# Hybrid trunk layer with latent attention, gated convolution and chunked recurrence

A Trainium2 kernel in Tile, and a series of changes to it. Each change is traced through the code, then its result is given.

Most weight stripes are loaded over the sync queue into `w32` tiles, scaled by a power of two taken from their sum of squares, and split into fp16 high and low parts. For each 128-column block, TensorE accumulates three products (high·high, high·low, low·high) in PSUM, and ScalarE or VectorE evacuates the result with the inverse scale. Scales are built as integers in the exponent field of a float: `half_exponent` halves the exponent of the sum, and the result is read through an F32 view. Side jobs are queued with `at` and traced by `catch_up` between stripes, while `band` sets priorities and `behind` adds same-engine ordering edges to instructions stored in `queued`. Data dependencies and slot reuse are tracked by Tile, which generates all semaphores.

## The inputs

The reference program's inputs, by name, type and shape:

~~~text
x: float32 [1, 512, 2048]
meta_tokens: float32 [16, 2048]
norm_gain: float32 [2, 2048]
final_norm_gain: float32 [2048]
rel_bias_table: float32 [32, 8]
w_in_even: float32 [1, 2048, 6480]
conv_w: float32 [1, 31, 1024]
conv_b: float32 [1, 1024]
conv_ln_gain: float32 [1, 1024]
conv_ln_bias: float32 [1, 1024]
kv_norm_gain: float32 [1, 256]
w_uk: float32 [1, 8, 256, 128]
w_uv: float32 [1, 8, 256, 128]
w_out_even: float32 [1, 2048, 2048]
w_in_odd: float32 [1, 2048, 8192]
lb_logits: float32 [2, 2048]
rec_norm_gain: float32 [1, 2048]
w_out_odd: float32 [1, 2048, 2048]
~~~

## The kernel

This version passes the check below. Parts that the changes do not touch are left out, as marked.

~~~python
import math
from contextlib import ExitStack
import numpy as np
import concourse.bass as bass
import concourse.bass_isa as bass_isa
import concourse.tile as tile
from concourse import mybir
from concourse._compat import with_exitstack
F32 = mybir.dt.float32
F32R = mybir.dt.float32r
F16 = mybir.dt.float16
U8 = mybir.dt.uint8
I32 = mybir.dt.int32
BF16 = mybir.dt.bfloat16
AF = mybir.ActivationFunctionType
OP = mybir.AluOpType
AX = mybir.AxisListType.X
SEQ = 512
NM = 16
T = SEQ + NM
HT = T // 2
D = 2048
KT = D // 128
HB = 8
NB = 4
TOPK = 128
CW = 31
NEG = -1e30
TAKEN = -3e38
BIG = 3e38
EPS = 1e-6
LN_EPS = 1e-5
BL = 1056
BOFF = 527
LEVELS = (1, 2, 4, 8, 16, 32, 64)
KS, QS = 2.0 ** 14, 1.0
EROLE = {"gt": "em", "gb": "em", "qh": "em", "rstd": "em", "u": "em",
# ... lines 38 to 41 left out
EVEN = "g0 s0 g1 s1 g2 s2 s3 s4 s5 s6 s7 k0 k1 k2 k3 g3 g4 h0 h1 h2 g5 h3 g6 h4 g7 h5 n0 h6 h7".split()
STAGE = ([([128, T], "z", 8)] * 8 + [([128, T], "Kh", 3)] * 3 + [([128, 5, 128], "Vt", 3)] * 3
         + [([128, T], "L", 5)] * 2)
V_G0, V_G1, V_GF = 0, 16, 32
V_CW = 48
V_CB = V_CW + 8 * CW
V_LG = V_CB + 8
V_LB = V_LG + 8
V_KV = V_LB + 8
V_LL0 = V_KV + 2
V_LL1 = V_LL0 + 16
V_RG = V_LL1 + 16
NV = V_RG + 16
S_KW, S_QI, S_C, S_GLU, S_GQ, S_GA = 0, 3, 1, 11, 27, 43
S_OE = 51
S_FQV = 67
S_G = S_FQV + 48
S_OO = S_G + 16
NS = S_OO + 16
@with_exitstack
def trunk_kernel(ctx: ExitStack, tc: tile.TileContext, x: bass.AP, w: bass.AP, wukv: bass.AP,
# ... lines 63 to 65 left out
    V, S, G, P, Q = nc.vector, nc.scalar, nc.gpsimd, nc.tensor, nc.sync
    def band(level):
        return tc.high_priority(level * 1000000)
    WGT, EVAC, SIDE, CONV = 5, 4, 3, 2
    consts = ctx.enter_context(tc.tile_pool(name="consts", bufs=1, side="left"))
    wpool = ctx.enter_context(tc.tile_pool(name="wpool", bufs=3, side="left"))
    main_ps = ctx.enter_context(tc.tile_pool(name="main_ps", bufs=3, space=bass.MemoryType.PSUM))
    side_ps = ctx.enter_context(tc.tile_pool(name="side_ps", bufs=3, space=bass.MemoryType.PSUM))
    dram = ctx.enter_context(tc.tile_pool(name="dram", bufs=1, space=bass.MemoryType.DRAM))
    def cst(shape, dt, name):
        return consts.tile(shape, dt, name=name, bufs=1)
    def ps1():
        return side_ps.tile([128, 512], F32, name="s1", bufs=4)
    def pso():
        return side_ps.tile([128, 512], F32, name="po", bufs=1)
# ... lines 81 to 89 left out
    def ones_of(val, name):
        t = cst([128, 128], F32, name)
        V.memset(t, val)
        return t
# ... lines 94 to 104 left out
    warm_in = wpool.tile([128, 1024], F16, name="wl", bufs=5)[:, :512]
    V.memset(warm_in, 1.0)
    warm = main_ps.tile([128, 512], F32, name="mps", bufs=3)
    for n in [512] * 10 + [264, 264, 512] * 6:
        P.matmul(warm[:, :n], warm_in[:, :128], warm_in[:, :n], start=True, stop=True)
    bandc.__exit__(None, None, None)
    def col(c):
        return vec[:, c:c + 1]
    EXP = float(2 ** 23)
    queued = {}
    def all_sum(out, src, op=None):
        queued["G"] = G.partition_all_reduce(out, src, channels=128, reduce_op=op or bass_isa.ReduceOp.add)
    def half_exponent(u, total):
        V.tensor_scalar(u, total.bitcast(I32), 24, 23, op0=OP.logical_shift_right, op1=OP.logical_shift_left)
    def scale_from(total, name, pool=consts):
        u = pool.tile([128, 1], I32, name=name + "u", bufs=1)
        half_exponent(u, total)
        sc = pool.tile([128, 1], I32, name=name + "s", bufs=1)
        V.tensor_scalar(sc, u, -1.0, 204 * EXP, op0=OP.mult, op1=OP.add)
        back = pool.tile([128, 1], F32, name=name + "b", bufs=1)
        V.tensor_scalar(back, u, 1.0, -27 * EXP, op0=OP.mult, op1=OP.add)
        return sc.bitcast(F32), back
# ... lines 127 to 145 left out
    def load_raw(s, pieces=1):
        w32 = wpool.tile([128, 2048], F32, name="w32", bufs=3)
        n = 2048 // pieces
        for i in range(pieces):
            queued["Q"] = Q.dma_start(w32[:, i * n:(i + 1) * n], w[s, :, i * n:(i + 1) * n])
        return w32
    def square_sum(src, ss):
        junk = wpool.tile([128, 2048], BF16, name="junk", bufs=1)
        S.activation(junk[:, :src.shape[-1]], src, AF.Square, accum_out=ss)
    def scales(total, back):
        u = wpool.tile([128, 1], I32, name="u", bufs=4)
        half_exponent(u, total)
        sc = wpool.tile([128, 1], I32, name="sc", bufs=4)
        V.tensor_scalar(sc, u, -1.0, 204 * EXP, op0=OP.mult, op1=OP.add)
        inv = wpool.tile([128, 1], I32, name="inv", bufs=4)
        V.tensor_scalar(inv, u, back, None, op0=OP.add)
        return sc.bitcast(F32), inv.bitcast(F32)
    def split_weights(src, sc):
        hi = wpool.tile([128, 1024], F16, name="wh", bufs=5)
        lo = wpool.tile([128, 1024], F16, name="wl", bufs=5)
        queued["S"] = S.activation(hi, src, AF.Identity, scale=sc)
        V.scalar_tensor_tensor(lo, src, sc, hi, op0=OP.mult, op1=OP.subtract)
        return hi, lo
    def behind(name):
        return tc.issue_after(queued[name].ins) if name in queued else ExitStack()
    def load(s, back, keep=None, known=None, early="S"):
        w32 = load_raw(s)
        if known is None:
            ss = wpool.tile([128, 1], F32, name="ss", bufs=4)
            with behind("S"), behind(early):
                square_sum(w32, ss)
            total = wpool.tile([128, 1], F32, name="tot", bufs=4) if keep is None else keep
            all_sum(total, ss)
            known = scales(total, back)
        sc, inv = known
        halves = [split_weights(w32[:, 1024 * n:1024 * (n + 1)], sc) for n in range(2)]
        return [h[0] for h in halves], [h[1] for h in halves], inv
    flow, clock, tasks = [], [0.0], []
    def at(us, job):
        tasks.append((us, len(tasks), job))
    def catch_up(last=False):
        tasks.sort(key=lambda v: v[:2])
        while tasks and (last or tasks[0][0] < clock[0]):
            us, _, job = tasks.pop(0)
            after = next((i for t, i in flow if t >= us), None)
            with tc.issue_after(after.ins) if after is not None else ExitStack():
                job()
            tasks.sort(key=lambda v: v[:2])
    def bank():
        return main_ps.tile([128, 512], F32, name="mps", bufs=3)
    def columns(wide):
        return (slice(0, HT), slice(HT, T)) if wide else (slice(NM, T),)
    def stripe(s, X, back, wide=True, order=(0, 1), ring=None, keep=None, known=None, early="S"):
        catch_up()
        cols = columns(wide)
        ring = [r or bank for r in ring or (None, None)]
        parts = [(r(), sl) for r, sl in zip(ring, cols)]
        parts = [(p[:, :sl.stop - sl.start], sl) for p, sl in parts]
        with band(WGT), behind("V"):
            hi, lo, inv = load(s, back, keep, known, early)
        queued.pop("V", None)
        for n, half in enumerate(order):
            for o, sl in parts:
                for k in range(8):
                    kt = half * 8 + k
                    xh, xl = X[kt]
                    ws = slice(k * 128, k * 128 + 128)
                    if xh.shape[-1] == SEQ:
                        sl = slice(0, SEQ)
                    P.matmul(o, hi[half][:, ws], xh[:, sl], start=n == 0 and k == 0, stop=False)
                    P.matmul(o, hi[half][:, ws], xl[:, sl], start=False, stop=False)
                    mm = P.matmul(o, lo[half][:, ws], xh[:, sl], start=False, stop=n == 1 and k == 7)
                    clock[0] += 3 * o.shape[-1] / 2350
                    flow.append((clock[0], mm))
        return parts, inv
    def raw_stripes(X, gain, todo):
        jobs = []
        for w32, m, ring in todo:
            ring = [r or bank for r in ring]
            parts = [(r(), sl) for r, sl in zip(ring, columns(True))]
            jobs.append((w32, m, [(p[:, :sl.stop - sl.start], sl) for p, sl in parts]))
            with band(WGT):
                for n in range(2):
                    v = w32[:, 1024 * n:1024 * (n + 1)].rearrange("p (k m) -> p k m", m=128)[:, :, :m]
                    V.tensor_tensor(v, v, vec[:, gain + 8 * n:gain + 8 * n + 8, None].to_broadcast([128, 8, m]),
                                    op=OP.mult)
        for k in range(KT):
            for w32, m, parts in jobs:
                for o, sl in parts:
                    queued["P"] = P.matmul(o[:m], w32[:, k * 128:k * 128 + m], X[k][:, sl],
                                           start=k == 0, stop=k == KT - 1)
        return [parts for w32, m, parts in jobs]
    def put(dst, parts, inv):
        o = T - dst.shape[-1]
        for p, sl in parts:
            S.activation(dst[:, sl.start - o:sl.stop - o], p[:dst.shape[0]], AF.Identity, scale=inv)
    def evac(dst, parts, rstd):
        o = T - dst.shape[-1]
        for p, sl in parts:
            V.tensor_tensor(dst[:, sl.start - o:sl.stop - o], p[:dst.shape[0]], rstd[:dst.shape[0], sl],
                            op=OP.mult)
    def split_rounded(pool, src):
        xh = pool.tile([128, T], F32R, name="ch", bufs=2)
        xl = pool.tile([128, T], F32R, name="cl", bufs=2)
        S.activation(xh, src, AF.Identity)
        V.tensor_tensor(xl, src, xh.bitcast(F32), op=OP.subtract)
        return xh, xl
    def split(pair, src, scale):
        xh, xl = pair[:, 0, :], pair[:, 1, :]
        queued["A"] = S.activation(xh, src, AF.Identity, scale=scale)
        V.scalar_tensor_tensor(xl, src, scale, xh, op0=OP.mult, op1=OP.subtract)
        return xh, xl
    def mean_bcast(ones, src, tmp, n=T, ring=(None, None)):
        pieces = []
        step = HT if n == T else n
        for o in range(0, n, step):
            p = (ring[len(pieces)] or ps1)()
            for j, s in enumerate(src):
                P.matmul(p[:, :step], ones, s[:, o:o + step], start=j == 0, stop=j == len(src) - 1)
            pieces.append((p[:, :step], slice(o, o + step)))
        return pieces
    def rstd_from(pieces, dst, eps, tmp=None):
        for p, sl in pieces:
            S.activation(dst[:, sl], p, AF.Ln, bias=eps)
            done = S.activation(dst[:, sl], dst[:, sl], AF.Exp, scale=-0.5)
            if tmp is not None:
                t = tmp[:, sl]
                S.activation(t, dst[:, sl], AF.Square)
                V.scalar_tensor_tensor(t, p, eps, t, op0=OP.add, op1=OP.mult)
                S.activation(t, t, AF.Identity, scale=-0.5, bias=c15)
                V.tensor_tensor(dst[:, sl], dst[:, sl], t, op=OP.mult)
        return done
    bdram = dram.tile([HB, 16, BL], F32, name="bdram")
    mbd = dram.tile([HB, 128, T], F32, name="mbd")
    h1d = dram.tile([KT, 128, T], F32, name="h1d")
    osum = [[dram.tile([128, 1024], F32, name=f"os{p}{i}") for i in range(4)] for p in range(7)]
    esum = [[dram.tile([128, 1024], F32, name=f"es{p}{i}") for i in range(4)] for p in range(8)]
    def sum_steps(sa, sb, d, first=0):
        k1, k2 = slice(first, first + 1024), slice(1024 - first, 2048 - first)
        a1, a2, b1, b2 = w[sa, :, k1], w[sa, :, k2], w[sb, :, k1], w[sb, :, k2]
        return [[(d[0], b1, 0), (d[2], a1, 0)], [(d[0], b2, 1), (d[2], b1, 1)], [(d[1], d[0], 0)],
                [(d[1], a1, 1)], [(d[3], d[1], 0)], [(d[3], a2, 1)]]
    def waves(first, sums, at=0):
        steps = [sum_steps(first + 2 * p, first + 2 * p + 1, d, at) for p, d in enumerate(sums)]
        return [t for h in range(len(sums) + 5) for p in range(len(sums)) if 0 <= h - p < 6 for t in steps[p][h - p]]
    def send(todo, n, name="G"):
        with band(CONV), behind(name):
            for _ in range(min(n, len(todo))):
                dst, src, add = todo.pop(0)
                G.dma_start(dst, src, accum_op=OP.add if add else OP.bypass)
    xp = ctx.enter_context(tc.tile_pool(name="xp", bufs=KT, side="left"))
    r1 = tc.tile_pool(name="r1", bufs=2, side="left")
    E = r1.__enter__()
    ev = ExitStack()
    epools = {"es": E, "ek": E}
    def et(shape, dt, name, bufs):
        return epools[EROLE.get(name, "es")].tile(shape, dt, name=name, bufs=bufs)
    for role in ("ec", "ei", "em"):
        epools[role] = ev.enter_context(tc.tile_pool(name=role, bufs=2, side="right"))
    def wide(dt=F32):
        return E.tile([128, 2 * T], dt, name="pa", bufs=4)
    X0 = []
    xin = []
    wc = []
    with band(WGT + 1):
        for k in range(KT):
            shape, name, bufs = STAGE[k]
# ... lines 313 to 319 left out
            if k in (3, 10):
                wc.append(load_raw(S_C + k // 10))
            xin.append(hin)
    sums = []
    with band(EVAC):
        for k in range(KT):
            if k in {0:("acc",2),6:("acc",2),11:("L",5)}:
                acc0 = et([128, T], F32, *{0:("acc",2),6:("acc",2),11:("L",5)}[k])
                sums.append(acc0)
                S.activation(acc0, xin[k], AF.Square)
            else:
                sq = et([128, T], F32, "sq", 3)
                S.activation(sq, xin[k], AF.Square)
                V.tensor_tensor(acc0, acc0, sq, op=OP.add)
    rstd0 = et([128, T], F32, "rstd", 1)
    with band(EVAC):
        queued["S"] = rstd_from(mean_bcast(ones_d, sums, None, ring=(pso, ps1)), rstd0, eps_r)
    with band(WGT):
        for k in range(KT):
            t = et([128, T], F32, "sq", 3)
            V.tensor_tensor(t, xin[k], rstd0, op=OP.mult)
            X0.append(split(xp.tile([128, 2, T], F16, name="x", bufs=KT), t, gains[:, 0, k:k + 1]))
        queued["X0"] = queued["A"]
    def bias_rows(h, q0, nq, s0, ns):
        return bass.AP(tensor=bdram.tensor,
                       offset=bdram.offset + h * 16 * BL + s0 - q0 + BOFF,
                       ap=[[BL - 8, nq // 8], [-1, 8], [1, ns]])
    def wk(t):
        return NM + 128 * (t + 1)
    kw = et([128, T], F32, "qh", 2)
    ps, cps = raw_stripes(xin, V_G0, [(wkw, 80, (None, None)), (wc[0], 128, (ps1, ps1))])
    cps = [cps] + raw_stripes(xin, V_G0, [(wc[1], 128, (None, ps1))])
# ... lines 352 to 354 left out
    with band(SIDE):
        p = ps1()
        with behind("P"):
          for t in range(NB):
            P.transpose(p[:, t * NM:(t + 1) * NM], kw[64:80, NM + 128 * t:NM + 128 * (t + 1)],
# ... lines 360 to 364 left out
        kih = epools["ei"].tile([128, T], F32R, name="kih", bufs=1)
        kil = epools["ei"].tile([128, T], F32R, name="kil", bufs=1)
        S.activation(kih, ki, AF.Identity)
        V.tensor_tensor(kil[:64], ki[:64], kih[:64].bitcast(F32), op=OP.subtract)
        V.tensor_tensor(kil[64:], ki[64:], ki[64:], op=OP.subtract)
    back0 = xscale[0][1]
    half0 = cst([128, 1], F32, "half0")
    V.tensor_scalar(half0, back0, -EXP, None, op0=OP.add)
    cn = []
    csq = []
    for j in range(2):
        c = et([128, T], F32, "gb", 2)
        with band(EVAC):
            evac(c, cps[j], rstd0)
        with band(SIDE):
            sq = et([128, T], F32, "sq", 3)
            S.activation(sq, c, AF.Square)
        cn.append(c)
        csq.append(sq)
    with band(SIDE):
        mf = et([128, T], F32, "z", 8)
        G.dma_start(mf[:, :len(LEVELS) * 64], lmask)
# ... lines 387 to 391 left out
        for o in range(0, BL, 352):
            oh = et([128, T], F32, "z", 8)
            G.dma_start(oh[:32, :352], onehot[:, o:o + 352])
            brow = et([128, T], F32, "z", 8)
            p = ps1()
            P.matmul(p[:HB, :352], rt, oh[:32, :352], start=True, stop=True)
            S.activation(brow[:HB, :352], p[:HB, :352], AF.Copy)
            G.dma_start(bdram[:, :, o:o + 352], brow[:HB, None, :352].to_broadcast([HB, 16, 352]))
    CX = []
    def latent():
        with band(EVAC):
            rc = et([128, T], F32, "acc", 2)
            pieces = mean_bcast(ones_c, csq, None)
            with behind("T"):
                ready = S.preload_act_table_set("natural_log_exp_and_others")
            with tc.issue_after(ready.ins):
                rstd_from(pieces, rc, eps_r, et([128, T], F32, "sq", 3))
        with band(SIDE):
            for j in range(2):
                V.scalar_tensor_tensor(cn[j], cn[j], col(V_KV + j), rc, op0=OP.mult, op1=OP.mult)
                CX.append(split_rounded(E, cn[j]))
    at(6.0, latent)
    blocks = [(0, NM)] + [(NM + 128 * b, 128) for b in range(NB)]
    def keys_values(pr):
        with band(WGT):
            w32 = wpool.tile([128, 2048], F32, name="w32", bufs=3)[:, :1024]
            Q.dma_start(w32, wukv[pr])
            hi = E.tile([128, 1024], F32R, name="uh", bufs=1)
            lo = E.tile([128, 1024], F32R, name="ul", bufs=1)
            S.activation(hi, w32, AF.Copy)
            V.tensor_tensor(lo, w32, hi.bitcast(F32), op=OP.subtract)
            ss = wpool.tile([128, 1], F32, name="ss", bufs=4)
            square_sum(w32[:, 512:], ss)
            all_sum(stat[:, 2, pr:pr + 1], ss)
        Ks = []
        for hh in range(2):
            Kh = et([128, T], F32, "Kh", 3)
            for half in range(2):
                sl = slice(half * HT, half * HT + HT)
                p = ps1()
                n = 0
                for k in range(2):
                    ws = slice((2 * hh + k) * 128, (2 * hh + k + 1) * 128)
                    for a, b in ((hi, 0), (hi, 1), (lo, 0)):
                        P.matmul(p[:, :HT], a[:, ws], CX[k][b][:, sl], start=n == 0, stop=n == 5)
                        n += 1
                S.activation(Kh[:, sl], p[:, :HT], AF.Copy, scale=128.0 ** -0.5)
            Ks.append(Kh)
        Vs = [et([128, 5, 128], F32, "Vt", 3) for _ in range(2)]
        for Vh in Vs:
            G.memset(Vh[:, 0, :], 0.0)
        for i, (s0, ns) in enumerate(blocks):
            p = ps1()
            n = 0
            for k in range(2):
                ws = slice(512 + k * 256, 512 + (k + 1) * 256)
                for a, b in ((hi, 0), (hi, 1), (lo, 0)):
                    P.matmul(p[:ns, :256], CX[k][b][:, s0:s0 + ns], a[:, ws], start=n == 0, stop=n == 5)
                    n += 1
            for hh in range(2):
                S.activation(Vs[hh][:ns, i, :], p[:ns, hh * 128:(hh + 1) * 128], AF.Copy)
        return Ks, Vs
    M = []
# ... lines 455 to 460 left out
    def scores(j):
        ps, inv = stripe(S_QI + j, X0, back0, wide=False, early="X0" if j == 0 else "S")
        catch_up()
        qab = E.tile([128, 2 * SEQ], F32R, name=("uh", "ul")[j % 2], bufs=1)
# ... lines 465 to 467 left out
        with band(EVAC):
            for q, hi, lw, hf, other in ((qa, qa, ql, lo, up), (qb, ql, qb, up, lo)):
                S.activation(hi[hf], ps[0][0][hf], AF.Identity, scale=inv[hf])
                V.scalar_tensor_tensor(lw[hf], ps[0][0][hf], inv[hf], hi[hf].bitcast(F32),
                                       op0=OP.mult, op1=OP.subtract)
                queued["X"] = G.dma_start(q[other], ql[hf])
        if j:
            send(later, 2, "X")
        def dots(t, hh):
            h, W = 2 * j + hh, wk(t)
            q = (qa, qb)[hh]
            qs = slice(128 * t, 128 * (t + 1))
            with band(SIDE):
                for s0, s1 in (((0, W),) if W <= 512 else ((0, HT), (HT, W))):
                    p = ps1()
# ... lines 483 to 489 left out
        for t in range(NB):
            for hh in range(2):
                at(clock[0] + (7.0 if j else 14.0) + 1.2 * (2 * t + hh), lambda t=t, hh=hh: dots(t, hh))
    def select(t):
        with band(SIDE):
            for _ in range(TOPK // 8):
                m8 = et([128, 8], F32, "m8", 2)
                V.max(m8, M[t])
                V.match_replace(M[t], m8, M[t], TAKEN)
            V.tensor_scalar(M[t], M[t], -2e38, NEG, op0=OP.is_gt, op1=OP.mult)
            queued["K"] = V.memset(M[t][:64, wk(t) - 64:], NEG)
    def select_later(t):
        at(clock[0] + 9.0 + 2.4 * t, lambda: select(t))
    Z = []
    def glu(i):
        ps, inv = stripe(S_GLU + 2 * i, X0, half0)
        g = et([128, T], F32, "gt", 3)
        with band(EVAC):
            for p, sl in ps:
                queued["T"] = S.activation(g[:, sl], p, AF.Tanh, scale=inv)
        aside(2 if i else 0, i > 2)
        ps, inv = stripe(S_GLU + 2 * i + 1, X0, back0)
        aside(2 if i else 0, i > 2)
        v = et([128, T], F32, "gt", 3)
        u = et([128, CW - 1 + T], F32, "u", 2)
        with band(EVAC):
            put(v, ps, inv)
            V.memset(u[:, :CW - 1], 0.0)
            V.scalar_tensor_tensor(u[:, CW - 1:], g, 1.0, v, op0=OP.add, op1=OP.mult)
        z = et([128, T], F32, "z", 8)
        catch_up()
        with band(CONV), behind("K"):
            V.tensor_scalar(z, u[:, :T], col(V_CW + i * CW), col(V_CB + i), op0=OP.mult, op1=OP.add)
            for j in range(1, CW):
                V.scalar_tensor_tensor(z, u[:, j:j + T], col(V_CW + i * CW + j), z, op0=OP.mult, op1=OP.add)
        Z.append(z)
    def gate(s, name, keep=None, known=None):
        ps, inv = stripe(s, X0, back0, keep=keep, known=known)
        catch_up()
        dst = et([128, T], F32, name, 2)
        a = et([128, T], F32, "gt", 3)
        with band(EVAC):
            put(a, ps, inv)
            S.activation(dst, a, AF.Tanh, scale=0.5)
            V.scalar_tensor_tensor(dst, dst, 1.0, a, op0=OP.add, op1=OP.mult)
        return dst
    MB = []
    def attend(h, qh, gb, Kh, Vt):
        state = {}
        base = clock[0]
        def softmax(t, nq, q0, W):
            e = et([128, T], F32, "L", 5)
            queued[f"B{h}"] = G.dma_start(e[:nq, :W], bias_rows(h, q0, nq, 0, W))
            if t < NB:
                queued["B"] = G.dma_start(e[:, :W], M[t], accum_op=OP.add)
            L = e
            st = et([128, 4], F32, "st", 3)
# ... lines 547 to 559 left out
        def rows(t):
            with band(SIDE):
                if t == NB:
                    state[t] = softmax(t, NM, 0, NM)
                else:
                    state[t] = softmax(t, 128, NM + 128 * t, wk(t))
        def turn(t):
            L = state[t]
# ... lines 568 to 608 left out
        def both():
            with band(SIDE):
                kv.append(keys_values(h // 2))
# ... lines 612 to 627 left out
    left = [(S_GA + i, n) for i in range(8) for n in range(2)] + [(S_OE + i, n) for i in range(4) for n in range(2)]
    def foreseen(sl, src):
        with band(EVAC):
            V.tensor_reduce(gasum[:, sl], src, axis=AX, op=OP.add)
            all_sum(gasum[:, sl], gasum[:, sl])
            half_exponent(gaq[:, 0, sl], gasum[:, sl])
            V.tensor_scalar(gaq[:, 1, sl], gaq[:, 0, sl], -1.0, 204 * EXP, op0=OP.mult, op1=OP.add)
    def foresee():
        with band(CONV), behind("S"):
            while seen:
                square_sum(*seen.pop(0))
            if left:
                s, n = left.pop(0)
                raw = wide()[:, :1024]
                S.dma_start(raw, w[s, :, 1024 * n:1024 * (n + 1)])
                seen.append((raw, gas[:, 23 - len(left):24 - len(left)]))
        if len(left) == 7:
            foreseen(slice(0, 8), gas[:, :16].rearrange("p (a b) -> p a b", b=2))
            V.tensor_scalar(gaq[:, 2, :8], gaq[:, 0, :8], back0, None, op0=OP.add)
    def aside(n, late):
        send(later, n)
        if late:
            foresee()
# ... lines 651 to 672 left out
        def spread(vs_):
            nonlocal rz
            with band(EVAC):
                rz = et([128, T], F32, "acc", 2)
                rstd_from(mean_bcast(ones_a, [vs_], None), rz, eps_l)
# ... lines 678 to 711 left out
    XA = [None] * 8
    PA, PB, PC, PD = ([None] * 8 for _ in range(4))
    def stage(i):
        if i == 7:
            XA[i] = MB[0]
            return
        shape, dt, name, bufs = (([128, CW - 1 + T], F32, "u", 2), ([128, T], F32R, "kih", 1),
                                 ([128, T], F32R, "kil", 1))[(0, 0, 1, 2, 0, 0, 1)[i]]
        XA[i] = et(shape, dt, name, bufs)[:, :T].bitcast(F32)
        with band(SIDE), behind("B6" if i < 4 else "B7"):
            G.dma_start(XA[i], mbd[i])
    whole, parts = [], []
    def form(half=False):
        if half:
            return parts.pop(0)
        if not whole:
            return xp.tile([128, 2, T], F16, name="x", bufs=KT)
        return whole.pop(0)()
    def slot(name, shape, bufs, dt=F32):
        def get():
            t = et(shape, dt, name, bufs)
            if len(shape) > 2:
                t = t.rearrange("p a b -> p (a b)")
            return t[:, :T].bitcast(F16).rearrange("p (a b) -> p a b", a=2)
        return get
    def attention_form(i):
        x = XA[i]
        with band(SIDE):
            V.tensor_tensor(x[:, t2], x[:, t1], x[:, t2], op=OP.subtract)
            if i % 2 == 0:
                pairs_of.append(wide().bitcast(F16).rearrange("p (c a b) -> p c a b", c=2, a=2))
            PA[i] = split(pairs_of[-1][:, i % 2], x, mxq[1])
    def mixed_forms(i):
        x, z = XA[i], MA[i]
        with band(SIDE):
            PB[i] = split(form(), z, mxq[0])
            V.scalar_tensor_tensor(z[:, t2], x[:, t2], 2.0, z[:, t2], op0=OP.mult, op1=OP.add)
            V.scalar_tensor_tensor(x[:, t1], x[:, t1], 2.0, z[:, t2], op0=OP.mult, op1=OP.subtract)
            V.tensor_tensor(z[:, t1], z[:, t1], z[:, t2], op=OP.subtract)
            PC[i] = split(form(), z, mxq[0])
            if not parts:
                last = xp.tile([128, 2, T], F16, name="x", bufs=KT).rearrange("p a b -> p (a b)")
                parts.extend(last[:, c * T:(c + 1) * T].rearrange("p (a b) -> p a b", a=2) for c in range(2))
            PD[i] = split(form(True), x[:, t1], mxq[0])
    pairs_of = []
    whole.extend(slot(n, [128, T], 2, F32R) for n in ("ch", "ch", "cl", "cl"))
    KV = [slot("Kh", [128, T], 3), slot("Vt", [128, 5, 128], 3)]
    whole.extend(KV * 2)
    whole.extend([slot("L", [128, T], 5)] * 4 + [slot("pt", [128, 5, 128], 2)] * 2 + KV)
    for name in ("uh", "ul"):
        u = E.tile([128, 1024], F32R, name=name, bufs=1).bitcast(F16)
        parts.extend(u[:, c * T:(c + 1) * T].rearrange("p (a b) -> p a b", a=2) for c in range(3))
    MA = []
# ... lines 765 to 785 left out
    r2 = tc.tile_pool(name="r2", bufs=1, side="right", reuse_waits="tile")
    r2p = r2.__enter__()
    up = tc.tile_pool(name="up", bufs=2, side="right", reuse_waits="tile")
    U = up.__enter__()
    rstd1 = r2p.tile([128, T], F32, name="rstd1", bufs=1)
    back1 = xscale[1][1]
    gss = r2p.tile([128, 16, 2], F32, name="gss", bufs=1)
    gstat = r2p.tile([128, 16], F32, name="gstat", bufs=1)
    oss = r2p.tile([128, 16, 2], F32, name="oss", bufs=1)
    raws = []
    def early_load(s):
        for o in (0, 1024):
            raw = ht([128, 1024], F32, "gw", 2)
            S.dma_start(raw, w[s, :, o:o + 1024])
            raws.append(raw)
    H1 = []
    HIN = []
    def residual0(name="h1", bufs=12):
        hin = U.tile([128, T], F32, name=name, bufs=bufs)
        G.dma_start(hin, x[len(HIN)])
        HIN.append(hin)
    with band(EVAC), behind("B7"):
        residual0("h0", 2)
        residual0("h0", 2)
        acc1 = U.tile([128, T], F32, name="acc1", bufs=1)
        U.tile([128, 1024], F32, name="w4", bufs=4)
        U.tile([128, T], F32, name="sq1", bufs=2)
# ... lines 813 to 815 left out
    def half_load(src):
        if not spare:
            t = wpool.tile([128, 2048], F32, name="w32", bufs=3)
            spare.extend((t[:, 1024:], t[:, :1024]))
        t = spare.pop()
        Q.dma_start(t, src)
        return t
    def product(p, ws, xs, start=True, stop=True, resume=True):
        hi, lo = ws
        for k in range(8):
            sl = slice(k * 128, k * 128 + 128)
            xh, xl = xs[k]
            for i, (wt, xt) in enumerate(((hi, xh), (hi, xl), (lo, xh))):
                P.matmul(p, wt[:, sl], xt, start=start and k == i == 0, stop=stop and k == 7 and i == 2,
                         skip_group_check=stop and not start and resume)
    def cut(X, sl):
        return [(xh[:, sl], xl[:, sl]) for xh, xl in X]
    def add(dst, p, scale):
        return V.scalar_tensor_tensor(dst, p, scale, dst, op0=OP.mult, op1=OP.add)
    def first_square(n):
        nonlocal done
        if n == 0:
            done = S.activation(acc1, HIN[n], AF.Square)
        else:
            sq = U.tile([128, T], F32, name="sq1", bufs=2)
            done = S.activation(sq, HIN[n], AF.Square)
            V.tensor_tensor(acc1, acc1, sq, op=OP.add)
        S.dma_start(h1d[n], HIN[n])
    def fourth(src):
        t = U.tile([128, 1024], F32, name="w4", bufs=4)
        Q.dma_start(t, src)
        return t
    def pair_begin(p):
        w11, w12, w22 = w[S_OE + 2 * p, :, 1024:], w[S_OE + 2 * p, :, :1024], w[S_OE + 2 * p + 1, :, :1024]
        with band(WGT):
            w11, s1 = half_load(w11), half_load(esum[p][0])
            ninv = wpool.tile([128, 1], F32, name="ninv", bufs=4)
# ... lines 853 to 857 left out
            else:
                w12, w22 = fourth(w12), fourth(w22)
                ss = wpool.tile([128, 4], F32, name="ss4", bufs=2)
# ... lines 861 to 863 left out
                one = wpool.tile([128, 2], F32, name="ss", bufs=4)
# ... lines 865 to 869 left out
    def pair_corner(p, raw, scale, ring):
# ... lines 871 to 879 left out
        with band(EVAC):
            c1 = U.tile([128, T], F32, name="sq1", bufs=2)[:, :HT]
# ... lines 882 to 937 left out
    with band(WGT):
        for n in range(KT):
            t = U.tile([128, 1024], F32, name="w4", bufs=4)[:, :T]
            V.tensor_tensor(t, H1[n], rstd1, op=OP.mult)
            X1.append(split(xp.tile([128, 2, T], F16, name="x", bufs=KT), t, gains[:, 1, n:n + 1]))
    up.__exit__(None, None, None)
    r1.__exit__(None, None, None)
    hp = ctx.enter_context(tc.tile_pool(name="hp", bufs=2, side="left", reuse_waits="tile"))
    def ht(shape, dt, name, bufs=1):
        return hp.tile(shape, dt, name=name, bufs=bufs)
# ... lines 948 to 973 left out
    ON = []
    nlev = [0]
    def halves(ap, m):
        v = ap.rearrange("p (n a m) -> p n a m", a=2, m=m)
        return v[:, :, 0, :], v[:, :, 1, :]
    def split16(hi, lo, src, scale):
        S.activation(hi, src, AF.Copy, scale=scale)
        V.scalar_tensor_tensor(lo, src, scale, hi, op0=OP.mult, op1=OP.subtract)
    def pairs(out, kh, kl, qh, ql):
        P.matmul(out, kh, qh, start=True, stop=False)
        P.matmul(out, kh, ql, start=False, stop=False)
        return P.matmul(out, kl, qh, start=False, stop=True)
    def rec_head(h, fz, q, v):
# ... lines 987 to 1014 left out
        A = ht([128, NB, 128], F32, "A", 2)
        kb, fb = k[:, NM:], f[:, NM:]
        def parts(slot, m, kall, q0):
            kh, kl, qh, ql = cur
            sel = (lambda t: t) if kall else (lambda t: halves(t, m)[0])
            split16(sel(kh[:, slot, :]), sel(kl[:, slot, :]), sel(kb), KS)
            split16(*[t[:, slot, :].rearrange("p (n m) -> p n m", m=m) for t in (qh, ql)], q0, QS)
        def products():
            kh, kl, qh, ql = cur
            p = ps1()
            def slot(i):
                for j in range(NB):
                    ks, qs = slice(128 * j, 128 * (j + 1)), slice(64 * j, 64 * (j + 1))
                    last = pairs(p[:, 256 * i + 64 * j:256 * i + 64 * (j + 1)], kh[:, i, ks], kl[:, i, ks],
                                 qh[:, i, qs], ql[:, i, qs])
                return last
            with tc.issue_after(slot(1).ins):
                slot(0)
            return p
# ... lines 1034 to 1128 left out
    HS = SEQ // 2
    MO = [None] * 16
    FA = [None] * 8
    FB = [None] * 8
    SLOTS = ["kt0h", "kt0l", "kt1h", "kt1l", "sh", "sl"] + [n for n in ("vt", "kk", "A", "f", "k") for _ in range(2)]
    SHAPE = {"vt": [128, 5, 128], "kk": [128, 4, 128], "A": [128, 4, 128], "f": [128, T], "k": [128, T],
             "sh": [128, SEQ], "sl": [128, SEQ]}
    def form_slot(name):
        if name not in SHAPE:
            return ht([128, 2, SEQ], F16, name)
        t = ht(SHAPE[name], F32, name, 1 if name in ("sh", "sl") else 2)
        if len(t.shape) > 2:
            t = t.rearrange("p a b -> p (a b)")
        return t[:, :SEQ].bitcast(F16).rearrange("p (a b) -> p a b", a=2)
    with band(SIDE):
        for c in range(2):
            square_sum(raws.pop(0), gss[:, 15, c:c + 1])
        gsum = ht([128, 16], F32, "gsum")
        V.tensor_reduce(gsum, gss, axis=AX, op=OP.add)
        all_sum(gstat, gsum)
        gu = ht([128, 16], I32, "gu")
        half_exponent(gu, gstat)
        gsc = ht([128, 16], I32, "gsc")
        V.tensor_scalar(gsc, gu, -1.0, 204 * EXP, op0=OP.mult, op1=OP.add)
        ginv = ht([128, 16], I32, "ginv")
        V.tensor_scalar(ginv, gu, back1, None, op0=OP.add)
        gsc, ginv = gsc.bitcast(F32), ginv.bitcast(F32)
# ... lines 1156 to 1158 left out
        V.tensor_tensor(gs[:, 0:1], gs[:, 0:1], vmax[:, 5:6], op=OP.mult)
        oscale, oback = scale_from(gs[:, 0:1], "mo")
        V.tensor_scalar(gs[:, 1:2], oscale, 0.5, None, op0=OP.mult)
    def group(i):
        xa, xb = ON[i], ON[8 + i]
        t1, t2 = slice(0, HS), slice(HS, SEQ)
        with band(SIDE):
            MO[i] = split(ht([128, 2, SEQ], F16, "on", 9), xa, gs[:, 1:2])
            MO[8 + i] = split(ht([128, 2, SEQ], F16, "on8", 9), xb, gs[:, 1:2])
            V.tensor_tensor(xa[:, t1], xa[:, t1], xa[:, t2], op=OP.subtract)
            V.tensor_tensor(xa[:, t2], xa[:, t2], xb[:, t2], op=OP.subtract)
            V.tensor_tensor(xb[:, t2], xb[:, t2], xa[:, t1], op=OP.add)
            V.tensor_tensor(xb[:, t1], xb[:, t1], xb[:, t2], op=OP.subtract)
            FA[i] = split(form_slot(SLOTS[2 * i]), xa, gs[:, 1:2])
            FB[i] = split(form_slot(SLOTS[2 * i + 1]), xb, gs[:, 1:2])
    oq = ht([128, 5, 8], F32, "oq")
    osci, oinvi, oninv = oq[:, 2, :].bitcast(I32), oq[:, 3, :].bitcast(I32), oq[:, 4, :]
    osc, oinv = oq[:, 2, :], oq[:, 3, :]
    def pair_scales(c):
        sl = slice(4 * c, 4 * c + 4)
        with band(EVAC):
            V.tensor_reduce(oq[:, 0, sl], oss[:, 8 * c:8 * c + 8, :].rearrange("p (a b) c -> p a (b c)", b=2),
                            axis=AX, op=OP.add)
            all_sum(oq[:, 1, sl], oq[:, 0, sl])
            u = ht([128, 4], I32, "ou", 2)
            half_exponent(u, oq[:, 1, sl])
            V.tensor_scalar(osci[:, sl], u, -1.0, 204 * EXP, op0=OP.mult, op1=OP.add)
            V.tensor_scalar(oinvi[:, sl], u, oback, None, op0=OP.add)
            V.tensor_scalar(oninv[:, sl], oinv[:, sl], -1.0, None, op0=OP.mult)
    ahead = 0
    def early_square():
        nonlocal ahead
        for c in range(2):
            square_sum(raws.pop(0), oss[:, ahead, c:c + 1])
        ahead += 1
        if ahead < KT:
            early_load(S_OO + ahead)
        if ahead % 8 == 0:
            pair_scales(ahead // 16)
    early_load(S_OO)
    for i in range(8):
        for h in (i, 8 + i):
            hc = slice(h, h + 1)
            ps, inv = stripe(S_G + h, X1, back1, wide=False, known=(gsc[:, hc], ginv[:, hc]))
            g = ht([128, T], F32, "ta", 2)
            th = ht([128, T], F32, "tb", 2)
            with band(EVAC):
                put(g[:, :SEQ], ps, inv)
                S.activation(th[:, :SEQ], g[:, :SEQ], AF.Tanh, scale=0.5)
                V.scalar_tensor_tensor(g[:, :SEQ], th[:, :SEQ], 1.0, g[:, :SEQ], op0=OP.add, op1=OP.mult)
            with band(SIDE):
                V.scalar_tensor_tensor(ON[h], ON[h], col(V_RG + h), g[:, :SEQ], op0=OP.mult, op1=OP.mult)
            with band(CONV), behind("S"):
                if h not in (0, 8) or i:
                    early_square()
        group(i)
    acc2 = ht([128, SEQ], F32, "sg", 2)
    H2 = [None] * KT
    def add_square(n, sl, gain=True):
        h2 = H2[n]
        if n == 0:
            S.activation(acc2[:, sl], h2[:, sl], AF.Square)
            sq = None
        else:
            sq = ht([128, SEQ], F32, "q", 2)
            last = S.activation(sq[:, sl], h2[:, sl], AF.Square)
            if n < KT - 1:
                V.tensor_tensor(acc2[:, sl], acc2[:, sl], sq[:, sl], op=OP.add)
        S.activation(h2[:, sl], h2[:, sl], AF.Identity, scale=col(V_GF + n))
        return (sq, last) if n == KT - 1 else None
    def residual(n):
        H2[n] = xp.tile([128, SEQ], F32, name="x", bufs=KT)
        G.dma_start(H2[n], h1d[n, :, NM:])
    def pair_weights(p):
        sa, sb, d = S_OO + 2 * p, S_OO + 2 * p + 1, osum[p]
        with band(WGT):
            return [split_weights(half_load(v), osc[:, p:p + 1])
                    for v in (w[sa, :, :1024], d[0], d[1], w[sa, :, 1024:], d[2], d[3], w[sb, :, 1024:])]
    t1, t2 = slice(0, HS), slice(HS, SEQ)
    x11, x21, x22 = cut(MO[:8], t1), cut(MO[8:], t1), cut(MO[8:], t2)
    y1, z3, z4, u2 = cut(FA, t1), cut(FA, t2), cut(FB, t1), cut(FB, t2)
    def pair_stripes(n):
        p = n // 2
        w11, s1, s2, w12, s3, s4, w22 = pair_weights(p)
        inv, ninv = oinv[:, p:p + 1], oninv[:, p:p + 1]
        with band(EVAC):
            residual(n)
# ... lines 1246 to 1249 left out
        with band(EVAC):
            c1 = ht([128, T], F32, "ta", 2)[:, :HS]
            S.activation(c1, a, AF.Identity, scale=inv)
            V.tensor_tensor(ha[:, t2], ha[:, t2], c1, op=OP.add)
            hb2 = hb.rearrange("p (a b) -> p a b", a=2)
# ... lines 1255 to 1280 left out
    with band(WGT):
        for n in (KT - 2, KT - 1):
            residual(n)
        W = {n: load(S_OO + n, oback, known=(osc[:, 7:8], oinv[:, 7:8])) for n in (KT - 2, KT - 1)}
    for c in range(2):
# ... lines 1286 to 1306 left out
        with band(EVAC if c else SIDE):
            at = 0
            for g, size in enumerate((4, 4, 4, 2, 2) if c else (2,) * 8):
                if c == 0:
                    o = ht([128, T], F32, "ta" if g % 2 else "fz", 2)
                elif g < 3:
                    o = wpool.tile([128, 2048], F32, name="w32", bufs=3)
                else:
                    o = wpool.tile([128, 1024], F16, name=("wh", "wl")[g - 3], bufs=5).bitcast(F32)
# ... lines 1316 to 1321 left out
def _bucket(d):
    n = np.abs(d)
    b = np.minimum(n, 8)
    for lim in (12, 16, 23, 32, 46, 64, 91):
        b = b + (n >= lim)
    return b + 16 * (d > 0)
# ... lines 1328 to 1360 left out
    def cols(v):
        return np.asarray(v).reshape(-1, 128).T
# ... lines 1363 to 1379 left out
_ORDER = ["x", "w", "wukv", "vecs", "relt", "onehot", "ident", "lmask"]
def kernel(**inputs):
# ... lines 1382 to 1387 left out
    for name in _ORDER:
        arrays[f"in_{name}_dram"] = lay[name]
        args.append(nc.dram_tensor(f"in_{name}_dram", lay[name].shape,
                                   mybir.dt.from_np(lay[name].dtype), kind="ExternalInput").ap())
    args.append(nc.dram_tensor("out_0_dram", (KT, 128, SEQ), F32, kind="ExternalOutput").ap())
# ... lines 1393 to 1398 left out
~~~

## The check

Each version is built for the chip and then run in the instruction-level simulator with its race detector on. The run must end, and the outputs must be finite and agree with the reference within bounds. A version can fail by a data race (a PSUM bank conflict among them), a semaphore race, a deadlock, NaN or inf, wrong values, a read of memory that it has not written, or a refusal by the build. The simulator fills memory that was never written with NaN and refuses most reads of bytes that still belong to an earlier tile. Tile gives a tile its slot at its first write; tiles of one tag take their slots in the order in which the code first writes them, while other ready work may be reordered; a deadlock over slots is found when the kernel is built.

## Change 1, to the kernel above

~~~diff
--- before.py
+++ after.py
@@ -339,7 +339,6 @@
             t = et([128, T], F32, "sq", 3)
             V.tensor_tensor(t, xin[k], rstd0, op=OP.mult)
             X0.append(split(xp.tile([128, 2, T], F16, name="x", bufs=KT), t, gains[:, 0, k:k + 1]))
-        queued["X0"] = queued["A"]
     def bias_rows(h, q0, nq, s0, ns):
         return bass.AP(tensor=bdram.tensor,
                        offset=bdram.offset + h * 16 * BL + s0 - q0 + BOFF,
@@ -398,19 +397,12 @@
             S.activation(brow[:HB, :352], p[:HB, :352], AF.Copy)
             G.dma_start(bdram[:, :, o:o + 352], brow[:HB, None, :352].to_broadcast([HB, 16, 352]))
     CX = []
-    def latent():
-        with band(EVAC):
-            rc = et([128, T], F32, "acc", 2)
-            pieces = mean_bcast(ones_c, csq, None)
-            with behind("T"):
-                ready = S.preload_act_table_set("natural_log_exp_and_others")
-            with tc.issue_after(ready.ins):
-                rstd_from(pieces, rc, eps_r, et([128, T], F32, "sq", 3))
-        with band(SIDE):
-            for j in range(2):
-                V.scalar_tensor_tensor(cn[j], cn[j], col(V_KV + j), rc, op0=OP.mult, op1=OP.mult)
-                CX.append(split_rounded(E, cn[j]))
-    at(6.0, latent)
+    with band(SIDE):
+        rc = et([128, T], F32, "acc", 2)
+        rstd_from(mean_bcast(ones_c, csq, None), rc, eps_r, et([128, T], F32, "sq", 3))
+        for j in range(2):
+            V.scalar_tensor_tensor(cn[j], cn[j], col(V_KV + j), rc, op0=OP.mult, op1=OP.mult)
+            CX.append(split_rounded(E, cn[j]))
     blocks = [(0, NM)] + [(NM + 128 * b, 128) for b in range(NB)]
     def keys_values(pr):
         with band(WGT):
@@ -506,7 +498,7 @@
         g = et([128, T], F32, "gt", 3)
         with band(EVAC):
             for p, sl in ps:
-                queued["T"] = S.activation(g[:, sl], p, AF.Tanh, scale=inv)
+                S.activation(g[:, sl], p, AF.Tanh, scale=inv)
         aside(2 if i else 0, i > 2)
         ps, inv = stripe(S_GLU + 2 * i + 1, X0, back0)
         aside(2 if i else 0, i > 2)
~~~

The change runs the body of `latent` in line under `band(SIDE)` instead of queueing it with `at(6.0, latent)`, and drops the table preload and the `queued["X0"]` and `queued["T"]` entries. Two things are to be checked: whether `rc`, the `sq` scratch tile and the `mean_bcast` pieces can get slots at their new place, and whether every remaining `behind` call is correct without those entries.

`rc` has tag `acc` with two slots. The earlier `acc` tiles come at `k` 0 and 6 of the square loop, and the `ones_d` matmuls that read them last are already traced. The scratch has tag `sq` with three slots: `csq` holds two, and each `t` of the `X0` loop is consumed by its own `split`. `mean_bcast` steps 528 columns by 264, so it takes two of four `s1` slots; the three `p` tiles of the `onehot` loop are each copied into `brow`. None of these readers uses `rc`, the pieces or `CX`, so every slot wait points backwards and no circle closes. `CX` is full before `keys_values` indexes it.

`behind` returns `ExitStack()` when its name is not in `queued`. `scores` still passes `early="X0"`, so that edge vanishes, but `square_sum` reads only `w32`, ordered by its DMA. `behind("T")` left with the old body. For Ln and Exp, the Trainium skill's page "ScalarE: Activation LUTs" says the compiler back end places a table load before every activation that needs one.

Verdict: it passes the check.

Result: the version passed the check.

## Change 2, to the kernel above

~~~diff
--- before.py
+++ after.py
@@ -401,11 +401,7 @@
     def latent():
         with band(EVAC):
             rc = et([128, T], F32, "acc", 2)
-            pieces = mean_bcast(ones_c, csq, None)
-            with behind("T"):
-                ready = S.preload_act_table_set("natural_log_exp_and_others")
-            with tc.issue_after(ready.ins):
-                rstd_from(pieces, rc, eps_r, et([128, T], F32, "sq", 3))
+            rstd_from(mean_bcast(ones_c, csq, None), rc, eps_r, et([128, T], F32, "sq", 3))
         with band(SIDE):
             for j in range(2):
                 V.scalar_tensor_tensor(cn[j], cn[j], col(V_KV + j), rc, op0=OP.mult, op1=OP.mult)
@@ -506,7 +502,7 @@
         g = et([128, T], F32, "gt", 3)
         with band(EVAC):
             for p, sl in ps:
-                queued["T"] = S.activation(g[:, sl], p, AF.Tanh, scale=inv)
+                S.activation(g[:, sl], p, AF.Tanh, scale=inv)
         aside(2 if i else 0, i > 2)
         ps, inv = stripe(S_GLU + 2 * i + 1, X0, back0)
         aside(2 if i else 0, i > 2)
~~~

The change removes the explicit activation-table preload and its two ordering edges from `latent`, and no longer records the Tanh of `glu` in `queued["T"]`. Two things are to be checked: whether the Ln and Exp in `rstd_from` run with their table set active without `preload_act_table_set`, and whether the writes to `rc` and its `sq` scratch tile stay ordered by data and slots alone.

`rstd_from` issues Ln, Exp, Square and Identity for each piece. The Trainium skill's page "ScalarE: Activation LUTs" states that a pass of the compiler back end puts a table load before every activation that needs one, and that `natural_log_exp_and_others` holds both Ln and Exp. The call that fills `rstd0` uses the same function with no preload beside it. The preload therefore chose when a table is loaded and which set it is; without it each function still gets a set that holds it.

The tile order in `latent` is the same on both sides: `rc`, two `s1` pieces of 264 columns, then the `sq` scratch. Each step shares a tile with the one before it: matmul to `p`, Ln into `dst`, Exp in place, Square into `t`, `scalar_tensor_tensor` from `p` and `t`, and the last product into `dst`, which the `cn[j]` lines read. Tile orders these by data. The dropped edges were same-engine scheduling edges, so taking them away adds no wait to a graph that had no circle. Tanh still writes `g` before `scalar_tensor_tensor` reads it.

Verdict: it passes the check.

Result: the version passed the check.

## Change 3, on top of change 2

~~~diff
--- before.py
+++ after.py
@@ -1178,9 +1178,9 @@
             all_sum(oq[:, 1, sl], oq[:, 0, sl])
             u = ht([128, 4], I32, "ou", 2)
             half_exponent(u, oq[:, 1, sl])
-            V.tensor_scalar(osci[:, sl], u, -1.0, 204 * EXP, op0=OP.mult, op1=OP.add)
-            V.tensor_scalar(oinvi[:, sl], u, oback, None, op0=OP.add)
-            V.tensor_scalar(oninv[:, sl], oinv[:, sl], -1.0, None, op0=OP.mult)
+            V.tensor_scalar(osc[:, sl], u, -1.0, 204 * EXP, op0=OP.mult, op1=OP.add)
+            V.tensor_scalar(oinv[:, sl], u, oback, None, op0=OP.add)
+            V.tensor_scalar(oninv[:, sl], oinv[:, sl].bitcast(F32), -1.0, None, op0=OP.mult)
     ahead = 0
     def early_square():
         nonlocal ahead
~~~

The change makes `pair_scales` write its scales through `osc` and `oinv` in place of `osci` and `oinvi`, and adds a bitcast to F32 where `oninv` is computed. Two things are to be checked: whether the output dtype of `osc` and `oinv` stores the exponent arithmetic on `u` as the intended bit patterns, and whether `oninv` is computed from the scale its readers expect.

`half_exponent` shifts the bits of the sum right by 24 and left by 23, so `u` holds m·2^23, where m is half the exponent field and at most 127. The next line computes (204 − m)·2^23. Stored through an I32 view, this integer is the bit pattern of 2^(77 − m). `osc` is `oq[:, 2, :]`, an F32 view, so VectorE stores the number itself, at least 77·2^23, about 6.5e8.

`pair_weights` passes `osc[:, p:p + 1]` to `split_weights`, where `hi`, an F16 tile of tag `wh`, receives `src` times that scale. A weight of 0.01 becomes at least 6.4e6, against an fp16 maximum of 65504, so `hi` fills with inf and `lo`, which subtracts `hi`, follows.

`oinv` is also an F32 view and stores `u` plus `oback` as a number, and the `bitcast(F32)` before `oninv` changes nothing, so both inverse scales are wrong. That second fault is met later, because they are applied to products and the weights are split before any product.

Verdict: it produces NaN or inf.

Result: the version produced NaN or inf.

~~~text
NonfiniteError: wh_21259 has 130788 nonfinite elements, 99.7833251953125%
~~~

## Change 4, on top of change 2

~~~diff
--- before.py
+++ after.py
@@ -1168,8 +1168,7 @@
             FA[i] = split(form_slot(SLOTS[2 * i]), xa, gs[:, 1:2])
             FB[i] = split(form_slot(SLOTS[2 * i + 1]), xb, gs[:, 1:2])
     oq = ht([128, 5, 8], F32, "oq")
-    osci, oinvi, oninv = oq[:, 2, :].bitcast(I32), oq[:, 3, :].bitcast(I32), oq[:, 4, :]
-    osc, oinv = oq[:, 2, :], oq[:, 3, :]
+    osc, oinv, oninv = oq[:, 2, :].bitcast(I32), oq[:, 3, :].bitcast(I32), oq[:, 4, :]
     def pair_scales(c):
         sl = slice(4 * c, 4 * c + 4)
         with band(EVAC):
@@ -1178,9 +1177,9 @@
             all_sum(oq[:, 1, sl], oq[:, 0, sl])
             u = ht([128, 4], I32, "ou", 2)
             half_exponent(u, oq[:, 1, sl])
-            V.tensor_scalar(osci[:, sl], u, -1.0, 204 * EXP, op0=OP.mult, op1=OP.add)
-            V.tensor_scalar(oinvi[:, sl], u, oback, None, op0=OP.add)
-            V.tensor_scalar(oninv[:, sl], oinv[:, sl], -1.0, None, op0=OP.mult)
+            V.tensor_scalar(osc[:, sl], u, -1.0, 204 * EXP, op0=OP.mult, op1=OP.add)
+            V.tensor_scalar(oinv[:, sl], u, oback, None, op0=OP.add)
+            V.tensor_scalar(oninv[:, sl], oinv[:, sl].bitcast(F32), -1.0, None, op0=OP.mult)
     ahead = 0
     def early_square():
         nonlocal ahead
@@ -1208,6 +1207,7 @@
                 if h not in (0, 8) or i:
                     early_square()
         group(i)
+    osc, oinv = osc.bitcast(F32), oinv.bitcast(F32)
     acc2 = ht([128, SEQ], F32, "sg", 2)
     H2 = [None] * KT
     def add_square(n, sl, gain=True):
~~~

The change makes `osc` and `oinv` I32 views of `oq`, writes them in `pair_scales`, and rebinds both names to F32 views after the loop over `group`. Two things are to be checked: whether every call of `pair_scales` finds `osc` and `oinv` bound to I32 views, and whether every read in `pair_weights`, `pair_stripes` and the last `load` calls finds F32 views.

The loop makes 16 trips, and `if h not in (0, 8) or i` skips two, so `early_square` runs 14 times there. At `ahead` 8 it calls `pair_scales(0)` while the names are I32 views, and columns 0 to 3 receive correct bit patterns. `ahead` leaves the loop at 14. Columns 4 to 7 belong to `pair_scales(1)`, which needs `ahead` 16 and so follows the rebinding. `pair_scales` looks up `osc` and `oinv` in the enclosing function when it is called, and there finds F32 views. It stores (204 − m)·2^23 as a number, at least 77·2^23 or about 6.5e8, where the bits of 2^(77 − m) were meant.

`pair_weights` and the last `load` read after the rebinding, so their views have the right dtype. The bytes of columns 4 to 7 are wrong: `split_weights`, given `osc[:, 7:8]` or `p` of 4 and above, multiplies a weight of 0.01 to over 6e6. That exceeds the fp16 maximum of 65504, so `hi`, tag `wh`, fills with inf.

Verdict: it produces NaN or inf.

Result: the version produced NaN or inf.

~~~text
NonfiniteError: wh_22202 has 130812 nonfinite elements, 99.8016357421875%
~~~
